# A change to a kernel

A Trainium2 kernel in Tile. Each change is traced through the code before it is run; then its result is given, and at the end why.

## The inputs

From the reference program:

~~~python
D_MODEL = 1024
BATCH = 1
SEQ = 256
DEPTH = 2
GRID_W = 64
HEAD_DIM = 64
ROPE_THETA = 10000.0
NEG_INF = -1e30
LN_EPS = 1e-5
A_HEADS = 8
A_KV_HEADS = 2
A_WINDOW = 128
A_BLOCK = 128
B_HEADS = 8
B_KH = 8
B_KW = 16
B_QW = 16
C_HEADS = 4
C_VDIM = 2 * HEAD_DIM
C_BLOCK = 128
D_WIDTH = 512
D_BLOCKS = 8
D_CONV = 4
LRU_C = 8.0
N_BRANCH = 4
BRANCH_W = 512
PEER_HEADS = 8
PEER_KEYS = 128
PEER_N = PEER_KEYS * PEER_KEYS
PEER_QDIM = 256
PEER_TOPK = 16
PEER_CHUNK = 128
ALPHA = (2.0 * DEPTH) ** 0.25
BETA = (8.0 * DEPTH) ** -0.25
A_Q = A_HEADS * HEAD_DIM
A_KV = A_KV_HEADS * HEAD_DIM
B_QKV = B_HEADS * HEAD_DIM
C_QK = C_HEADS * 2 * HEAD_DIM
C_V = C_HEADS * C_VDIM
GATE_COLS = N_BRANCH * D_MODEL
IN_SPLITS = (A_Q, A_KV, A_KV, B_QKV, B_QKV, B_QKV, C_QK, C_QK, C_V, D_WIDTH, D_WIDTH, GATE_COLS)
IN_COLS = A_Q + 2 * A_KV + 3 * B_QKV + 2 * C_QK + C_V + 2 * D_WIDTH + GATE_COLS
kernel_name = 'hybrid_gated_encoder'
~~~

The reference program's inputs, by name, type and shape:

~~~text
x: float32 [1, 256, 1024]
c: float32 [1, 1024]
w_ada: float32 [2, 1024, 6144]
b_ada: float32 [2, 6144]
w_in: float32 [2, 1024, 8960]
b_gate: float32 [2, 4096]
a_sink: float32 [2, 8]
b_rpb: float32 [2, 8, 15, 31]
c_lambda: float32 [2, 4, 64]
c_norm_g: float32 [2, 512]
d_conv_w: float32 [2, 4, 512]
d_conv_b: float32 [2, 512]
d_wa: float32 [2, 2, 8, 64, 64]
d_ba: float32 [2, 2, 512]
d_wx: float32 [2, 2, 8, 64, 64]
d_bx: float32 [2, 2, 512]
d_lam: float32 [2, 2, 512]
w_branch: float32 [2, 4, 512, 1024]
w_out: float32 [2, 1024, 1024]
ln_g: float32 [2, 2, 1024]
ln_b: float32 [2, 2, 1024]
p_wq: float32 [2, 1024, 2048]
p_subkeys: float32 [2, 8, 2, 128, 128]
p_u: float32 [2, 16384, 1024]
p_v: float32 [2, 16384, 1024]
~~~

## The kernel

This version passes the check below. Parts that the changes do not touch are left out, as marked.

~~~python
import math
from collections import deque
from contextlib import ExitStack
from itertools import cycle
import numpy as np
import concourse.bass as bass
import concourse.tile as tile
from concourse import mybir
F32 = mybir.dt.float32
F32R = mybir.dt.float32r
BF = mybir.dt.bfloat16
F16 = mybir.dt.float16
I32 = mybir.dt.int32
U32 = mybir.dt.uint32
AF = mybir.ActivationFunctionType
OP = mybir.AluOpType
AX = mybir.AxisListType.X
DEPTH, T, D = 2, 256, 1024
NC8 = 8
ALPHA = (2.0 * DEPTH) ** 0.25
EPS = 1e-5
NEG = -1e30
NAREA = 3
NCAND = 4 * 16 + 12 * 4
LATE = 320 + DEPTH * 384
VLAST = 3
GSCALE = 4096.0
P_BADA, P_BG, P_LNG, P_LNB = 0, 96, 160, 192
P_NG, P_CW, P_CB, P_BA, P_BX, P_LAM = 224, 232, 264, 272, 288, 304
NPRM = 320
C_ID, C_PERM, C_IOTA, C_COS, C_SIN, C_MA, C_MB = 0, 128, 256, 384, 640, 896, 1152
NCST = 1216
AQ, AK, AV, BQ, BK, BV, CQ, CK, CV, DX, DG, GATE = 0, 4, 5, 6, 10, 14, 18, 22, 26, 30, 34, 38
ADA = [n for m in range(8) for n in (8 + m, m)] + list(range(16, 48))
class Background:
    def __init__(self, width):
        self.active, self.pending = [None] * width, deque()
    def add(self, make):
        self.pending.append(make)
    def step(self, lane):
        if self.active[lane] is None:
            if not self.pending:
                return None
            self.active[lane] = self.pending.popleft()(lane)
        try:
            return next(self.active[lane])
        except StopIteration:
            self.active[lane] = None
            return 0.0
    def round(self):
        return any([self.step(i) is not None for i in range(len(self.active))])
    def run(self, budget):
        while budget > 0:
            c = self.step(0)
            if c is None:
                return 0.0
            budget -= c
        return -budget
class InOrder:
    def __init__(self, tc, engine):
        self.tc, self.engine = tc, engine
    def __getattr__(self, name):
        f = getattr(self.engine, name)
        return lambda *a, **k: self.tc.keep_in_program_order(f(*a, **k))
class Job:
    def __init__(self, src=None, mm=None, post=None, func=None, pre=None):
        self.src, self.mm, self.post, self.func, self.pre = src, mm, post, func, pre
        self.ready, self.hooks, self.area, self.split = False, [], False, None
def hybrid_encoder(tc, A, stop=None, dump=None):
    nc = tc.nc
    es = ExitStack()
    with es:
        pass
        pp = es.enter_context(tc.tile_pool(name="persist", bufs=1))
        big = es.enter_context(tc.tile_pool(name="big", bufs=1))
        hp = es.enter_context(tc.tile_pool(name="hp", bufs=1))
        st = es.enter_context(tc.tile_pool(name="stream", bufs=2))
        wk = es.enter_context(tc.tile_pool(name="work", bufs=2))
        dr = es.enter_context(tc.tile_pool(name="dram", bufs=1, space=bass.MemoryType.DRAM))
        ps = es.enter_context(tc.tile_pool(name="psum", bufs=1, space=bass.MemoryType.PSUM))
        _body(tc, nc, A, pp, big, hp, st, wk, ps, dr, stop, dump)
def _body(tc, nc, A, pp, big, hp, st, wk, ps, dr, stop, dump):
    V, S, PE = nc.vector, nc.scalar, nc.tensor
    VB, SB = InOrder(tc, V), InOrder(tc, S)
    def bank(k, shape, dt=F32, name="bk"):
        return ps.tile(shape, dt, name=f"{name}{k}", tag=f"k{k}")
    prm = pp.tile([128, NPRM], F32, name="prm")
    nc.sync.dma_start(prm, A["prm"])
    xd = dr.tile([128, NC8, T], F32, name="xd")
    mods = [pp.tile([128, 48], F32, name=f"mods{l}") for l in range(DEPTH)]
    sink = pp.tile([128, 16], F32, name="sink")
    lam = pp.tile([128, DEPTH], F32, name="lamv")
    cst = pp.tile([128, 896], F32, name="cst")
    ident, perm, iota = (cst[:, o:o + 128] for o in (C_ID, C_PERM, C_IOTA))
    cos, sin = cst[:, C_COS:C_COS + T], cst[:, C_SIN:C_SIN + T]
    mska = pp.tile([128, 2, 128], BF, name="mska")
    mskb = pp.tile([128, 64], BF, name="mskb")
    idbf = pp.tile([128, 128], BF, name="idbf")
    iota16 = pp.tile([128, 128], F16, name="iota16")
    ones = pp.tile([128, 1], F32, name="ones")
    sp2 = pp.tile([128, 16], F32, name="sp2")
    spn = pp.tile([128, 16], F32, name="spn")
    hba = pp.tile([128, 32], F32, name="hba")
    hbg = pp.tile([128, 64], F32, name="hbg")
    fold = pp.tile([128, 2, 2, NC8], F32, name="fold")
    opsc = pp.tile([128, NC8], F32, name="opsc")
    state = {"left": [], "leaving": []}
    def make_cact(parts=(0, 1)):
        if 0 in parts:
            one = wk.tile([1, 128], F32, name="onerow", tag="t1k", bufs=5)
            V.memset(one, 1.0)
            state["crow"] = one, []
            for k in range(2):
                c = wk.tile([1, 512], F32, name="crow", tag=f"e{k}", bufs=1)
                th = wk.tile([1, 512], F32, name="silu", tag="pts", bufs=2)
                S.dma_start(c, A["c"][:, k * 512:(k + 1) * 512])
                S.activation(th, c, AF.Tanh, scale=0.5)
                V.scalar_tensor_tensor(c, th, 1.0, c, op0=OP.add, op1=OP.mult)
                state["crow"][1].append(c)
        if 1 in parts:
            one, cs = state["crow"]
            cact = wk.tile([128, D], F32, name="cact", tag="cx", bufs=1)
            for k in range(2):
                p = bank(4 + k, [128, 512], name="cb")
                PE.matmul(p, one, cs[k], start=True, stop=True)
                S.activation(cact[:, k * 512:(k + 1) * 512], p, AF.Copy, scale=0.5)
            state["cact"] = cact
    make_cact()
    def late_setup():
        nc.sync.dma_start(cst, A["cst"][:, :896])
        late = state["raws"][:, NAREA * D:]
        tmp = late[:, :320]
        nc.sync.dma_start(tmp, A["cst"][:, 896:])
        for t, n in ((sink, "a_sink"),):
            nc.sync.dma_start(t, bass.AP(tensor=A[n].tensor, offset=A[n].offset, ap=[[0, 128], [1, 16]]))
        V.tensor_copy(mska, tmp[:, :256].rearrange("p (a b) -> p a b", a=2))
        V.tensor_copy(mskb, tmp[:, 256:])
        V.tensor_copy(idbf, ident)
        V.tensor_copy(iota16, iota)
        V.memset(ones, 1.0)
        V.tensor_scalar(hba, prm[:, P_BA:P_BA + 32], 0.5, None, op0=OP.mult)
        V.tensor_scalar(hbg, prm[:, P_BG:P_BG + 64], 0.5, None, op0=OP.mult)
        lt = late[:, 320:320 + DEPTH * 256].rearrange("p (l a b d) -> p l a b d", l=DEPTH, a=2, b=2)
        nc.sync.dma_start(lt.rearrange("p l a b d -> p (l a b d)"),
                          bass.AP(tensor=A["c_lambda"].tensor, offset=A["c_lambda"].offset, ap=[[0, 128], [1, DEPTH * 256]]))
        d2 = late[:, 320 + DEPTH * 256:].rearrange("p (a d) -> p a d", d=64)
        V.tensor_tensor(d2, lt.rearrange("p l a b d -> p (l a) b d")[:, :, 0], lt.rearrange("p l a b d -> p (l a) b d")[:, :, 1], op=OP.mult)
        s4 = wk.tile([128, DEPTH, 2], F32, name="lams", tag="tiny")
        V.tensor_reduce(s4.rearrange("p l a -> p (l a)"), d2, AX, OP.add)
        e4 = wk.tile([128, DEPTH, 2], F32, name="lame", tag="tiny")
        S.activation(e4, s4, AF.Exp)
        for l in range(DEPTH):
            V.tensor_tensor(lam[:, l:l + 1], e4[:, l, 0:1], e4[:, l, 1:2], op=OP.subtract)
            V.tensor_scalar(lam[:, l:l + 1], lam[:, l:l + 1], 0.8 - 0.6 * math.exp(-0.3 * l), None, op0=OP.add)
        lm = prm[:, P_LAM:P_LAM + 16]
        w = wk.tile([128, 6, 16], F32, name="sp", tag="tiny")
        V.tensor_scalar(w[:, 0], lm, -1.0, None, op0=OP.mult)
        V.tensor_tensor(w[:, 1], w[:, 0], lm, op=OP.min)
        S.activation(w[:, 1], w[:, 1], AF.Exp)
        V.tensor_scalar(w[:, 2], w[:, 1], 2.0, None, op0=OP.add)
        V.reciprocal(w[:, 3], w[:, 2])
        V.tensor_tensor(w[:, 2], w[:, 1], w[:, 3], op=OP.mult)
        V.tensor_tensor(w[:, 3], w[:, 2], w[:, 2], op=OP.mult)
        V.tensor_scalar(w[:, 4], w[:, 3], 2.0 / 19, 2.0 / 17, op0=OP.mult, op1=OP.add)
        for k in (15, 13, 11, 9, 7, 5, 3, 1):
            V.tensor_tensor(w[:, 4], w[:, 4], w[:, 3], op=OP.mult)
            V.tensor_scalar(w[:, 4], w[:, 4], 2.0 / k, None, op0=OP.add)
        V.tensor_tensor(w[:, 4], w[:, 4], w[:, 2], op=OP.mult)
        V.scalar_tensor_tensor(w[:, 5], w[:, 0], 0.0, w[:, 4], op0=OP.max, op1=OP.add)
        V.tensor_scalar(sp2, w[:, 5], 2.0, None, op0=OP.mult)
        V.tensor_scalar(spn, w[:, 5], -4.0, None, op0=OP.mult)
    bgs = dict(attn=Background(2), tail=Background(1), lru=Background(1), small=Background(1), topk=Background(1))
    def drain():
        drain_small()
        drain_small()
        while any([b.round() for b in bgs.values()]):
            pass
    def drained(b):
        while b.round():
            pass
    def drain_small():
        for make in state["left"]:
            bgs["small"].add(make)
        state["left"], state["leaving"] = state["leaving"], []
        drained(bgs["small"])
    def split_hi(hi, src, scale=1.0):
        return S.activation(hi, src, AF.Copy, scale=scale)
    def split_lo(lo, src, hi):
        return V.tensor_tensor(lo, src, hi.bitcast(F32), op=OP.subtract)
    def prod(out, whi, wlo, xhi, xlo, n, start=True, stop=True):
        for c in range(n):
            PE.matmul(out, wlo(c), xhi(c), start=start and c == 0, stop=False)
            PE.matmul(out, whi(c), xlo(c), start=False, stop=False)
            PE.matmul(out, whi(c), xhi(c), start=False, stop=stop and c == n - 1)
    def ada_load(l, i, buf, k=None):
        if k is None:
            nc.sync.dma_start(buf.rearrange("p a b -> p (a b)"), A["w_ada"][l, i])
        else:
            with behind(state["load"]):
                nc.sync.dma_start(buf[:, k], A["w_ada"][l, i, :, k * D:(k + 1) * D])
    def ada_sum(l, i, buf, ks=(0, 1)):
        for k in ks:
            n = ADA[2 * i + k]
            V.tensor_tensor_reduce(out=buf[:, k], in0=buf[:, k], in1=state["cact"], scale=1.0,
                                   scalar=prm[:, P_BADA + 48 * l + n:P_BADA + 48 * l + n + 1],
                                   op0=OP.mult, op1=OP.add, accum_out=mods[l][:, n:n + 1])
    def mains(ks):
        state["banks"] = cycle(ks)
    def main_bank(shape, name):
        return bank(next(state["banks"]), shape, name=name)
    def new_chunks(name):
        return big.tile([128, 8, T], F32, name=name, tag="gB2")
    def new_areas(tag, more=0):
        state["areas"] = big.tile([128, NAREA, 2, NC8, 128], F32R, name="areas", tag="gB0")
        state["raws"] = big.tile([128, NAREA * D + more], F32, name="raws", tag=tag)
    def area_load(i, j):
        nc.sync.dma_start(state["raws"][:, i * D:(i + 1) * D], j.src)
    def area_split(i, j):
        raw = state["raws"][:, i * D:(i + 1) * D].rearrange("p (c m) -> p c m", c=NC8)
        j.split = state["areas"][:, i, 0], state["areas"][:, i, 1]
        split_hi(j.split[0], raw)
        split_lo(j.split[1], raw, j.split[0])
    def behind(*ins):
        es = ExitStack()
        for i in ins:
            es.enter_context(tc.issue_after(i.ins))
        return es
    def new_h():
        hi = hp.tile([128, NC8, T], F32R, name="hhi", tag="hhi")
        lo = hp.tile([128, NC8, T], F32R, name="hlo", tag="hlo")
        return hi, lo
    def stats(r, m, direct):
        if m == 0:
            state["ss"] = wk.tile([128, 2, T], F32, name="lnss", tag="pts", bufs=2)
            state["rs"] = [r]
            S.activation(state["ss"][:, 1], r, AF.Square)
            return
        ss = state["ss"]
        sq = wk.tile([128, T], F32, name="sq", tag="t1k", bufs=5)
        S.activation(sq, r, AF.Square)
        if m < NC8 - direct:
            V.tensor_tensor(ss[:, 0], state["rs"][0], r, op=OP.add)
            state["rs"] = [ss[:, 0]]
        else:
            state["rs"].append(r)
        state["stats_end"] = V.tensor_tensor(ss[:, 1], ss[:, 1], sq, op=OP.add)
    def rsqrt(y, hv):
        w = wk.tile([128, 2, 2], F32, name="newton", tag="newton")
        V.tensor_scalar(w[:, 0].bitcast(I32), hv.bitcast(I32), -0.5, float(0x5f3759df - 2 ** 31 - 2 ** 22), op0=OP.mult, op1=OP.add)
        for k in range(3):
            for t in range(2):
                V.scalar_tensor_tensor(w[:, 1, t:t + 1], w[:, 0, t:t + 1], w[:, 0, t:t + 1], hv[:, t:t + 1], op0=OP.mult, op1=OP.mult)
            V.scalar_tensor_tensor(w[:, 0] if k < 2 else y, w[:, 1], 1.5, w[:, 0], op0=OP.subtract, op1=OP.mult)
    def bcast_col(out, col):
        PE.transpose(out, col.to_broadcast([128, 128]), ident)
    def norm(r, emit):
        with behind(state["stats_end"]):
            split_los(split_his(nsplit + 1 + sum(j.area for j in srcs[nsplit:nsplit + NAREA])))
        stp = bank(7, [128, 2, 2], name="lnst")
        for i, xs in enumerate((state["rs"], [state["ss"][:, 1]])):
            for k, x in enumerate(xs):
                for t in range(2):
                    PE.matmul(stp[:, i, t:t + 1], x[:, t * 128:(t + 1) * 128], ones, start=i == k == t == 0, stop=k == len(xs) - 1,
                              skip_group_check=True)
        w = wk.tile([128, 4, 2], F32, name="lnw", tag="lnw")
        V.tensor_scalar(w[:, 0], stp[:, 0], -1.0 / D, None, op0=OP.mult)
        V.tensor_scalar(w[:, 1], stp[:, 1], 1.0 / D, EPS, op0=OP.mult, op1=OP.add)
        for t in range(2):
            V.scalar_tensor_tensor(w[:, 2, t:t + 1], w[:, 0, t:t + 1], w[:, 0, t:t + 1], w[:, 1, t:t + 1], op0=OP.mult, op1=OP.subtract)
        V.tensor_scalar(w[:, 3], w[:, 2], -0.5, EPS / 2, op0=OP.mult, op1=OP.max)
        rs = wk.tile([128, 2, 2], F32, name="rs", tag="rs")
        rsqrt(rs[:, 0], w[:, 3])
        V.tensor_tensor(rs[:, 1], w[:, 0], rs[:, 0], op=OP.mult)
        b = [bank(6 + i, [128, T], name="lnb") for i in range(2)]
        for i in range(2):
            for t in range(2):
                bcast_col(b[i][:, t * 128:(t + 1) * 128], rs[:, i, t:t + 1])
        for ms in ((0,), (1, 2), (3, 4), (5, 6), (7,)):
            for i, op in enumerate((OP.mult, OP.add)):
                for m in ms:
                    V.tensor_tensor(r[:, m], r[:, m], b[i], op=op)
            for m in ms:
                emit(m)
    def norm_to_h(r, hi, lo, sc, sh, g, b):
        V.tensor_scalar(fold[:, 1, 0], g, ALPHA, None, op0=OP.mult)
        V.tensor_scalar(fold[:, 1, 1], b, ALPHA, None, op0=OP.mult)
        V.tensor_scalar(opsc, sc, 1.0, None, op0=OP.add)
# ... lines 288 to 291 left out
        def emit(m):
            h = wk.tile([128, T], F32, name="hf", tag="t1k", bufs=5)
            S.activation(h, r[:, m], AF.Identity, scale=fold[:, 0, 0, m:m + 1], bias=fold[:, 0, 1, m:m + 1])
            marks["hi"] = split_hi(hi[:, m], h)
            marks["lo"] = split_lo(lo[:, m], h, hi[:, m])
# ... lines 297 to 303 left out
    def areas_of(js, before, n):
        for i, j in enumerate(js[:NAREA]):
            j.area = True
            before[n].hooks.append(lambda i=i, j=j: area_load(i, j))
            before[n + 1 + i].hooks.append(lambda i=i, j=j: area_split(i, j))
    def start_chunk(m):
        ada_sum(0, m, state["ada"][:, m])
        if m == 0:
            state["h"] = new_h()
        hi, lo = state["h"]
        x = state["x"][:, m]
        V.tensor_scalar(opsc[:, m:m + 1], mods[0][:, 8 + m:9 + m], 1.0, None, op0=OP.add)
        h = wk.tile([128, T], F32, name="hf", tag="t1k", bufs=5)
        S.activation(h, x, AF.Identity, scale=opsc[:, m:m + 1], bias=mods[0][:, m:m + 1])
        split_hi(hi[:, m], h)
        split_lo(lo[:, m], h, hi[:, m])
    def start_x():
# ... lines 321 to 324 left out
        state["ada"] = big.tile([128, 8, 2, D], F32, name="ada0", tag="gA")
# ... lines 326 to 332 left out
    def start_end():
        x = state["x"]
        S.activation(x, x, AF.Copy, scale=ALPHA)
        S.dma_start(xd, x)
    def layer(l):
        pv = lambda o, w=1: prm[:, o:o + w]
        def mix_begin():
            m = big.tile([128, 64, T], F32, name="mixA", tag="gA")
            state["m"] = m
            state["bh"] = (big.tile([128, 24, T], F32R, name="mixB0", tag="gB0"), big.tile([128, 8, T], F32R, name="mixB2", tag="gB2"))
            mains((0, 1, 5))
            mf = m.rearrange("p a b -> p (a b)")
            state["wblk"] = mf[:, 55 * 256:63 * 256].rearrange("p (k j) -> p k j", k=16)
            nc.sync.dma_start(state["wblk"], A["d_w"][l])
            state["dxp"] = mf[:, 34 * 256:34 * 256 + 4 * 260].rearrange("p (c t) -> p c t", c=4)
            V.memset(state["dxp"][:, :, 0:2], 0.0)
            V.memset(state["dxp"][:, :, 258:259], 0.0)
        def w_in_job(n, post):
            def mm(hi, lo):
                out = main_bank([128, T], name="main")
                state["out"] = out
                xh, xl = state["h"]
                prod(out, lambda c: hi[:, c], lambda c: lo[:, c], lambda c: xh[:, c], lambda c: xl[:, c], NC8)
                return out
            return Job(src=A["w_in"][l, n], mm=mm, post=post)
        def rope_post(n, slot, scale):
            def post(out):
                raw = wk.tile([128, T], F32, name="ropex", tag="t1k", bufs=5)
                S.activation(raw, out, AF.Copy, scale=scale)
                def gen(lane):
                    yield 0.0
                    rot = bank(2, [128, T], name="rot")
                    PE.matmul(rot, perm, raw, start=True, stop=True)
                    dst = state["m"][:, slot]
                    V.tensor_tensor(dst, raw, cos, op=OP.mult)
                    t2 = wk.tile([128, T], F32, name="ropet", tag="t1k", bufs=5)
                    V.tensor_tensor(t2, rot, sin, op=OP.mult)
                    V.tensor_tensor(dst, dst, t2, op=OP.add)
                state["leaving"].append(gen)
            return post
        def copy_post(slot, scale=1.0):
            def post(out):
                S.activation(state["m"][:, slot], out, AF.Copy, scale=scale)
            return post
        def v_post(dst):
            def post(out):
                raw = wk.tile([128, T], F32, name="vx", tag="t1k", bufs=5)
                S.activation(raw, out, AF.Copy)
                def gen(lane):
                    yield 0.0
                    p = bank(2, [128, 2, 128], name="vt")
                    for t in range(2):
                        PE.transpose(p[:, t], raw[:, t * 128:(t + 1) * 128], ident)
                    V.tensor_copy(dst(), p)
                state["leaving"].append(gen)
            return post
        def vdst(slot, n, k):
            def f():
                v = state["m"][:, slot:slot + n].rearrange("p a b -> p (a b)").rearrange("p (t e) -> p t e", t=2)
                return v[:, :, k * 128:(k + 1) * 128]
            return f
        def vtok(slot, n):
            return state["m"][:, slot:slot + n].rearrange("p a b -> p (a b)").rearrange("p (t e) -> p t e", t=2)
        def bchunk(a, k):
            k = 16 * a + k
            return state["bh"][0][:, k] if k < 24 else state["bh"][1][:, k - 24]
        def bsplit(src, k):
            split_hi(bchunk(0, k), src)
            split_lo(bchunk(1, k), src, bchunk(0, k))
        def to_keys(e, lane):
            pt = bank(3 + lane, [128, 2, T], name="pt")
            for t in range(2):
                for kc in range(2):
                    PE.transpose(pt[:, kc, t * 128:(t + 1) * 128], e[:, t, kc * 128:(kc + 1) * 128], ident)
            S.activation(e, pt, AF.Copy)
            return e
        def e_tile(lane, g):
            if lane == 0:
                return wk.tile([128, 2, T], F32, name="e", tag=f"e{g}", bufs=1)
            return wk.tile([128, 2, T], F32, name="e", tag="pts", bufs=2)
        def scores(s, q, k, pb, mask):
            for t in range(2):
                PE.matmul(s[:, t], q[pb:pb + 64, t * 128:(t + 1) * 128], k[pb:pb + 64], start=True, stop=mask is None)
                if mask is not None:
                    mask(s, t)
        def mask_a(s, t):
            PE.matmul(s[:, t, 128 * (1 - t):128 * (2 - t)], idbf, mska[:, t], start=False, stop=True)
        def mask_b(s, t):
            PE.matmul(s[:, t].rearrange("p (a b) -> p a b", a=4), idbf, mskb[:, None, :].to_broadcast([128, 4, 64]), start=False, stop=True)
        def pair(lane, branch, c):
# ... lines 423 to 425 left out
            for g in range(2):
# ... lines 427 to 437 left out
                w = wk.tile([128, 5, 2], F32, name="aw", tag=f"aw{lane}", bufs=2)
                e = e_tile(lane, g)
                if branch == 0:
                    V.tensor_reduce(w[:, 0], s, AX, OP.max)
                    V.tensor_scalar(w[:, 1], w[:, 0], sink[:, 8 * l + h:8 * l + h + 1], -1.0, op0=OP.max, op1=OP.mult)
                    for t in range(2):
                        S.activation(e[:, t], s[:, t], AF.Exp, bias=w[:, 1, t:t + 1], accum_out=w[:, 2, t:t + 1])
                    S.activation(w[:, 3], w[:, 1], AF.Exp, bias=sink[:, 8 * l + h:8 * l + h + 1])
                else:
                    for t in range(2):
                        V.tensor_tensor_reduce(out=e[:, t], in0=s[:, t], in1=state["bias"][:, t, h], scale=1.0, scalar=-3e38,
                                               op0=OP.add, op1=OP.max, accum_out=w[:, 0, t:t + 1])
                    V.tensor_scalar(w[:, 1], w[:, 0], -1.0, None, op0=OP.mult)
                    for t in range(2):
                        S.activation(e[:, t], e[:, t], AF.Exp, bias=w[:, 1, t:t + 1], accum_out=w[:, 2, t:t + 1])
                yield 1.0
                if branch == 0:
                    V.tensor_tensor(w[:, 2], w[:, 2], w[:, 3], op=OP.add)
                V.reciprocal(w[:, 4], w[:, 2])
                for t in range(2):
                    V.tensor_scalar(e[:, t], e[:, t], w[:, 4, t:t + 1], None, op0=OP.mult)
                yield 0.6
                yield 0.0
                pts.append(to_keys(e, lane))
                yield 0.9
            for kc in range(2):
                for g in range(2):
                    PE.matmul(o[64 * g:64 * g + 64], vsl[g](kc), pts[g][:, kc], start=kc == 0, stop=kc == 1)
            bsplit(o, 4 * branch + c)
        def load_bias():
            b = state["m"][:, 39:55].rearrange("p a b -> p (a b)").rearrange("p (t h k) -> p t h k", h=8, t=2)
            state["bias"] = b
            for t in range(2):
                nc.sync.dma_start(b[:, t].rearrange("p h k -> p (h k)"), A["rpb"][l, t])
        def head_c(lane, c):
            m = state["m"]
            e = []
            w = wk.tile([128, 2, 5, 2], F32, name="cw", tag="cw", bufs=2)
            for g in range(2):
                s = bank(3 + g, [128, 2, T], name="s")
                scores(s, m[:, 13 + c], m[:, 17 + c], 64 * g, None)
                V.tensor_reduce(w[:, g, 0], s, AX, OP.max)
                V.tensor_scalar(w[:, g, 1], w[:, g, 0], -1.0, None, op0=OP.mult)
                e.append(e_tile(c % 2, g))
                for t in range(2):
                    S.activation(e[g][:, t], s[:, t], AF.Exp, bias=w[:, g, 1, t:t + 1], accum_out=w[:, g, 2, t:t + 1])
            yield 1.8
            V.reciprocal(w[:, :, 4], w[:, :, 2])
            V.tensor_scalar(w[:, 1, 4], w[:, 1, 4], lam[:, l:l + 1], -1.0, op0=OP.mult, op1=OP.mult)
            for t in range(2):
                V.tensor_scalar(e[1][:, t], e[1][:, t], w[:, 1, 4, t:t + 1], None, op0=OP.mult)
                V.scalar_tensor_tensor(e[0][:, t], e[0][:, t], w[:, 0, 4, t:t + 1], e[1][:, t], op0=OP.mult, op1=OP.add)
# ... lines 490 to 492 left out
            def tail(lane):
                yield 0.0
                o = bank(6 + c % 2, [128, T], name="oc")
                for kc in range(2):
                    PE.matmul(o, vtok(26, 4)[:, kc, 128 * c:128 * c + 128], pts[:, kc], start=kc == 0, stop=kc == 1)
                od = m[:, 13 + c]
                S.activation(od, o, AF.Copy)
                sq = wk.tile([128, T], F32, name="sqc", tag="t1k", bufs=5)
                S.activation(sq, o, AF.Square)
                yield 0.7
                stc = bank(2, [128, 2], name="stc")
                for t in range(2):
                    PE.matmul(stc[:, t:t + 1], sq[:, t * 128:(t + 1) * 128], ones, start=True, stop=True)
                ms = wk.tile([128, 2, 2], F32, name="msc", tag="cms", bufs=2)
                V.tensor_scalar(ms[:, 0], stc, 0.5 / 128, EPS / 2, op0=OP.mult, op1=OP.add)
# ... lines 508 to 513 left out
                ng = wk.tile([128, 1], F32, name="ngc", tag="cng", bufs=2)
# ... lines 515 to 560 left out
        jobs.append(Job(func=mix_begin))
        first = len(jobs)
        for c in range(4):
            def dxpost(out, c=c):
                S.activation(state["dxp"][:, c, 2:2 + T], out, AF.Copy)
# ... lines 566 to 568 left out
        jobs.append(Job(func=lambda: bgs["lru"].add(lru)))
# ... lines 570 to 573 left out
        def a_ready():
            for c in range(4):
                bgs["attn"].add(lambda lane, c=c: pair(lane, 0, c))
# ... lines 577 to 587 left out
                def b_ready():
                    drained(bgs["lru"])
                    load_bias()
                    for c in range(4):
                        bgs["attn"].add(lambda lane, c=c: pair(lane, 1, c))
# ... lines 593 to 597 left out
        begin_areas.append([j for j in jobs[first:] if j.src is not None])
        def gate_post(k):
            def post(out):
                S.activation(state["gt"][:, k], out, AF.Tanh, scale=0.5, bias=hbg[:, 32 * l + k:32 * l + k + 1])
            return post
        def gates_begin():
            state["gt"] = big.tile([128, 32, T], F32, name="mixG", tag="gB1")
        jobs.append(Job(func=gates_begin))
# ... lines 606 to 608 left out
                def c_ready():
                    drained(bgs["attn"])
                    def heads(lane):
                        for c in range(4):
                            yield from head_c(lane, c)
                            yield 0.0
                    bgs["attn"].add(heads)
                jobs.append(Job(func=c_ready))
        def merge_begin():
            drain()
            state["mx"] = new_h()
            state["r"] = state["m"][:, 5:13]
            nc.sync.dma_start(state["r"], xd)
        jobs.append(Job(func=merge_begin))
        def branch_job(m, half):
            def mm(hi, lo):
                out = main_bank([128, 2, T], name="main")
                for b in range(2):
                    o = 4 * (2 * half + b)
                    prod(out[:, b], lambda c: hi[:, 4 * b + c], lambda c: lo[:, 4 * b + c],
                         lambda c: bchunk(0, o + c), lambda c: bchunk(1, o + c), 4)
                return out
            def post(out):
                gt = state["gt"].rearrange("p (b m) t -> p b m t", m=NC8)[:, 2 * half:2 * half + 2, m]
                tag = "pts" if half else f"e{m % 2}"
                t = wk.tile([128, 2, T], F32, name="gm", tag=tag, bufs=2 if half else 1)
                V.scalar_tensor_tensor(t, gt, 1.0, out, op0=OP.add, op1=OP.mult)
                if half == 0:
                    state["acc"] = t
                else:
                    V.tensor_tensor(t, t, state["acc"], op=OP.add)
                    acc = wk.tile([128, T], F32, name="gacc", tag="t1k", bufs=5)
                    V.tensor_tensor(acc, t[:, 0], t[:, 1], op=OP.add)
                    xh, xl = state["mx"]
                    split_hi(xh[:, m], acc, scale=0.5)
                    V.scalar_tensor_tensor(xl[:, m], acc, 0.5, xh[:, m].bitcast(F32), op0=OP.mult, op1=OP.subtract)
# ... lines 645 to 648 left out
        def stage(i):
            buf = state["m"][:, 55:63].rearrange("p (a b) c -> p a (b c)", a=2)
            ada_load(l, 8 + i // 2, buf, i % 2)
        def staged(i):
            buf = state["m"][:, 55:63].rearrange("p (a b) c -> p a (b c)", a=2)
            ada_sum(l, 8 + i // 2, buf, (i % 2,))
# ... lines 655 to 658 left out
        def out_begin():
            new_areas("gB1")
            sk = new_chunks("subk").rearrange("p a (b c) -> p (a b) c", b=2)
            nc.sync.dma_start(sk, A["subk"][l])
            state["sk"] = sk
        def out_job(m):
            def mm(hi, lo):
                out = main_bank([128, T], name="main")
                xh, xl = state["mx"]
                prod(out, lambda c: hi[:, c], lambda c: lo[:, c], lambda c: xh[:, c], lambda c: xl[:, c], NC8)
                return out
            def post(out):
                r = state["r"][:, m]
                V.scalar_tensor_tensor(r, out, mods[l][:, 16 + m:17 + m], r, op0=OP.mult, op1=OP.add)
                stats(r, m, 1)
            return Job(src=A["w_out"][l, m], mm=mm, post=post)
# ... lines 675 to 680 left out
        def ln1():
            state["h"] = new_h()
            hi, lo = state["h"]
            norm_to_h(state["r"], hi, lo, mods[l][:, 32:40], mods[l][:, 24:32],
                      pv(P_LNG + 16 * l, 8), pv(P_LNB + 16 * l, 8))
        jobs.append(Job(func=ln1))
        def peer_begin():
            mains((0, 1, 5))
            state["GA"] = big.tile([128, 64, T], F32, name="GA", tag="gA")
            tk = big.tile([128, 8192], F32, name="topk", tag="gB1")
            o = 0
            def take(shape, dt=F32):
                nonlocal o
                n = int(np.prod(shape))
                a = tk[:, o:o + n]
                o += n
                if dt != F32:
                    a = a.bitcast(dt)
                if len(shape) == 2:
                    return a.rearrange("p (a b) -> p a b", a=shape[0])
                if len(shape) == 3:
                    return a.rearrange("p (a b c) -> p a b c", a=shape[0], b=shape[1])
                return a
# ... lines 704 to 715 left out
            ijg = wk.tile([128, 4, T, 2], F16, name="ijg", tag="cx", bufs=1)
# ... lines 717 to 721 left out
        jobs.append(Job(func=peer_begin))
        def top16(sets):
            for val, vals, idx, rep in sets:
                VB.max(vals[:, 0:8], val)
            for val, vals, idx, rep in sets:
                VB.match_replace(rep, vals[:, 0:8], val, -3e38)
            for val, vals, idx, rep in sets:
                VB.max(vals[:, 8:16], rep)
            for val, vals, idx, rep in sets:
                VB.max_index(idx[:, 0:8], vals[:, 0:8], val)
            for val, vals, idx, rep in sets:
                VB.max_index(idx[:, 8:16], vals[:, 8:16], rep)
        def scores_gen(k, q):
            def gen(lane):
                tk = state["tk"]
                yield 0.0
                sp = bank(2, [128, 2, 128], name="ssc")
                for t in range(2):
                    PE.matmul(sp[:, t], q[:, t * 128:(t + 1) * 128], state["sk"][:, k], start=True, stop=True)
                s = tk["s"][k]
                S.activation(s, sp, AF.Copy)
                def top(lane):
                    top16([(s[:, t], tk["sv"][t][:, k], tk["si"][:, 16 * t + k], tk["rep"][t]) for t in range(2)])
                    yield 2.05
                bgs["topk"].add(top)
            return gen
        def select_gen():
# ... lines 749 to 777 left out
            sm = wk.tile([128, 2, 16], F32, name="gsum", tag="tiny")
# ... lines 779 to 810 left out
        def slots(lo, hi):
            out = []
            for a, b, key in ((0, 64, "GA"), (64, 88, "GB0"), (88, 96, "GB2"), (96, 128, "GB1")):
                x, y = max(a, lo), min(b, hi)
                if x < y:
                    out.append(state[key][:, x - a:y - a])
            return out
        def weights_gen():
            NB = 4
# ... lines 820 to 822 left out
            def onehots(t0):
                a = wk.tile([128, 2, NB, 128], F16, name="oha", tag=f"e{t0 // NB % 2}", bufs=1)
                b = wk.tile([128, NB, 128], F16, name="ohb", tag="pts", bufs=2)
                V.tensor_tensor(view(a[:, 0]), cols, per_token("iT", t0), op=OP.is_equal)
                V.tensor_tensor(view(b), cols, per_token("jT", t0), op=OP.is_equal)
                V.tensor_tensor(view(a[:, 1]), view(a[:, 0]), per_token("gL", t0), op=OP.mult)
                V.tensor_tensor(view(a[:, 0]), view(a[:, 0]), per_token("gH", t0), op=OP.mult)
                return a, b
            state["GB0"] = big.tile([128, 24, T], F32, name="GB0", tag="gB0")
            state["GB2"] = big.tile([128, 8, T], F32, name="GB2", tag="gB2")
            state["GB1"] = big.tile([128, 32, T], F32, name="GB1", tag="gB1")
# ... lines 834 to 860 left out
        def topk_all(lane):
            yield from select_gen()
            yield from weights_gen()
        def wq_job(k):
            def mm(hi, lo):
                out = main_bank([128, T], name="main")
                xh, xl = state["h"]
                prod(out, lambda c: hi[:, c], lambda c: lo[:, c], lambda c: xh[:, c], lambda c: xl[:, c], NC8)
                return out
            def post(out):
                q = wk.tile([128, T], F32, name="qf", tag="t1k", bufs=5)
                S.activation(q, out, AF.Copy)
                state["leaving"].append(scores_gen(k, q))
                if k == 15:
                    drain_small()
                    drain_small()
                    bgs["topk"].add(topk_all)
# ... lines 878 to 881 left out
        def u_job(j):
            def mm(hi, lo):
                out = main_bank([128, T], name="main")
                xh, xl = state["h"]
                prod(out, lambda c: hi[:, c], lambda c: lo[:, c], lambda c: xh[:, c], lambda c: xl[:, c], NC8)
                return out
            def post(out):
                while j >= 64 and state["GB0"] is None:
                    bgs["topk"].step(0)
                dst = slots(j, j + 1)[0][:, 0]
                n = state["tok"]
                if n:
                    t = wk.tile([128, T], F32, name="gel", tag="t1k", bufs=5)
                    S.activation(t[:, :n], out[:, :n], AF.Gelu_apprx_tanh)
                    if n < T:
                        S.activation(dst[:, n:], out[:, n:], AF.Gelu_apprx_tanh)
                    V.tensor_tensor(dst[:, :n], dst[:, :n], t[:, :n], op=OP.mult)
                else:
                    S.activation(dst, out, AF.Gelu_apprx_tanh)
                state["jc"] = j + 1
# ... lines 902 to 904 left out
        def v_begin():
            drain()
            state["acc4"] = [bank(k, [128, 2, T], name="vacc") for k in range(4)]
        jobs.append(Job(func=v_begin))
        def v_job(j):
            def pre():
                src = slots(j, j + 1)[0][:, 0]
                tag = ("e0", "e1", "pts", "pts")[j % 4]
                w = wk.tile([128, 2, T], F32R, name="wv", tag=tag, bufs=2 if tag == "pts" else 1)
                split_hi(w[:, 0], src)
                split_lo(w[:, 1], src, w[:, 0])
                state["wv", j] = w[:, 0], w[:, 1]
            def three(m, hi, lo, wh, wl, first, last):
                o = state["acc4"][m // 2][:, m % 2]
                PE.matmul(o, hi[:, m], wl, start=first and m % 2 == 0, stop=False, skip_group_check=True)
                PE.matmul(o, lo[:, m], wh, start=False, stop=False, skip_group_check=True)
                PE.matmul(o, hi[:, m], wh, start=False, stop=last, skip_group_check=True)
            def mm(hi, lo):
                held.append((hi, lo) + state.pop(("wv", j)))
                if j < 128 - VLAST:
                    for m in range(NC8):
                        three(m, *held[-1], j == 0, False)
                    held.clear()
                elif j == 127:
                    for m in range(NC8):
                        for i, x in enumerate(held):
                            three(m, *x, False, i == VLAST - 1)
            return Job(src=A["p_v"][l, j], mm=mm, pre=pre)
        held = []
        def load_r():
            r = new_chunks("r2")
            new_areas("gA")
            nc.sync.dma_start(r, xd)
            state["r"] = r
        vjobs = []
        todo = [(l, 20 + i) for i in range(4)] + ([(l + 1, i) for i in range(8)] if l + 1 < DEPTH else [])
        def vstage(i, k):
            if k == 0:
                state["ada", i % 2] = hp.tile([128, 2, D], F32, name="adav", tag=("hhi", "hlo")[i % 2])
            ada_load(*todo[i], state["ada", i % 2], k)
        for j in range(128):
            vjobs.append(v_job(j))
            jobs.append(vjobs[-1])
            if j in (1, 3):
                vjobs[-1].hooks.append(lambda j=j: make_cact((j // 2,)))
            if j == 110:
                jobs.append(Job(func=load_r))
        for i in range(len(todo)):
            for k in range(2):
                vjobs[10 * i + 5 * k].hooks.append(lambda i=i, k=k: vstage(i, k))
                vjobs[10 * i + 5 * k + 4].hooks.append(lambda i=i, k=k: ada_sum(*todo[i], state["ada", i % 2], (k,)))
        if l + 1 < DEPTH:
            state["vjobs"] = vjobs
        def ln2():
            r = state["r"]
            gq = wk.tile([128, NC8], F32, name="gq", tag="gq", bufs=1)
            V.tensor_scalar(gq, mods[l][:, 40:48], 1.0 / GSCALE, None, op0=OP.mult)
            for m in range(NC8):
                V.scalar_tensor_tensor(r[:, m], state["acc4"][m // 2][:, m % 2], gq[:, m:m + 1], r[:, m],
                                       op0=OP.mult, op1=OP.add)
                stats(r[:, m], m, 2)
            g, b = pv(P_LNG + 16 * l + 8, 8), pv(P_LNB + 16 * l + 8, 8)
            if l + 1 < DEPTH:
                state["h"] = new_h()
                hi, lo = state["h"]
                norm_to_h(r, hi, lo, mods[l + 1][:, 8:16], mods[l + 1][:, 0:8], g, b)
            else:
                def emit(m):
                    S.activation(r[:, m], r[:, m], AF.Identity, scale=g[:, m:m + 1], bias=b[:, m:m + 1])
                    nc.sync.dma_start(A["out"][:, m], r[:, m])
                norm(r, emit)
        jobs.append(Job(func=ln2))
    jobs.append(Job(func=start_x))
    for m in range(NC8):
        jobs.append(Job(func=lambda m=m: start_chunk(m)))
    jobs.append(Job(func=start_end))
    jobs.append(Job(func=late_setup))
# ... lines 982 to 984 left out
        j.area = True
# ... lines 986 to 990 left out
    srcs = [j for j in jobs if j.src is not None]
    nload = nsplit = 0
    NRAW, LOOK = 3, 2
    def load(n):
        nonlocal nload
        while nload < min(n, len(srcs)):
            j = srcs[nload]
            if not j.area:
                j.raw = st.tile([128, NC8, 128], F32, name="raw", tag="raw", bufs=NRAW)
                state["load"] = nc.sync.dma_start(j.raw.rearrange("p a b -> p (a b)"), j.src)
            nload += 1
    def split_his(n):
        nonlocal nsplit
        lows = []
        while nsplit < min(n, len(srcs)):
            j = srcs[nsplit]
            if not j.area:
                load(nsplit + 1)
                hi = st.tile([128, NC8, 128], F32R, name="whi", tag="whi", bufs=LOOK + 1)
                lo = st.tile([128, NC8, 128], F32R, name="wlo", tag="wlo", bufs=LOOK + 1)
                split_hi(hi, j.raw)
                lows.append((lo, j.raw, hi))
                j.split = (hi, lo)
            nsplit += 1
        return lows
    def split_los(lows):
        for x in lows:
            split_lo(*x)
        ahead = 0
        n = nsplit
        while ahead < NRAW and n < len(srcs):
            ahead += not srcs[n].area
            n += 1
        load(n)
# ... lines 1025 to 1027 left out
    for i, j in enumerate(jobs):
# ... lines 1029 to 1041 left out
        if nxt.pre is not None:
            nxt.pre()
            nxt.ready = True
        with behind(*state.get("behind", ())):
            lows = split_his(k + 1 + LOOK)
            if lows:
                state["behind"] = ()
        hi, lo = j.split
        for f in j.hooks:
            f()
        for name in ("lru", "attn", "tail"):
            bgs[name].round()
        over = bgs["topk"].run(1.6 - over)
        split_los(lows)
        out = j.mm(hi, lo)
        if j.post is not None:
            last = lambda p=j.post, o=out: p(o)
        k += 1
    if last is not None:
        last()
    if dump is not None:
        dump(state)
def _consts():
    ident = np.eye(128, dtype=np.float32)
    perm = np.zeros((128, 128), np.float32)
    for m in range(128):
        perm[m + 32 if m % 64 < 32 else m - 32, m] = 1.0
    iota = np.broadcast_to(np.arange(128, dtype=np.float32), (128, 128))
    inv = (1.0 / (np.float32(10000.0) ** (np.arange(0, 64, 2, dtype=np.float32) / np.float32(64)))).astype(np.float32)
    ang = np.arange(T, dtype=np.float32)[:, None] * inv[None, :]
    p = np.arange(128)
    cos = np.cos(ang).astype(np.float32)[:, p % 32].T
    sin = np.sin(ang).astype(np.float32)[:, p % 32].T * np.where(p % 64 < 32, -1.0, 1.0).astype(np.float32)[:, None]
    q, k = np.arange(128)[:, None], np.arange(128)[None, :]
    ma = np.concatenate([np.where(k <= q, 0.0, NEG), np.where(k >= q, 0.0, NEG)], axis=1).astype(np.float32)
    qc, kc = q % 64, np.arange(64)[None, :]
    c0 = np.clip(qc - 8, 0, 48)
    mb = np.where((kc >= c0) & (kc < c0 + 16), 0.0, NEG).astype(np.float32)
    return np.ascontiguousarray(np.concatenate([ident, perm, iota, cos, sin, ma, mb], axis=1).astype(np.float32))
def _cols(a, n):
    return a.reshape(-1, n, 128).transpose(2, 0, 1).reshape(128, -1)
def _blocks(w):
    L, K, N = w.shape
    return np.ascontiguousarray(w.reshape(L, K // 128, 128, N // 128, 128).transpose(0, 3, 2, 1, 4)).reshape(L, N // 128, 128, K)
def layout(i):
    i = {k: np.asarray(v) for k, v in i.items()}
    heads = [c + 4 * g for c in range(4) for g in range(2)]
    o = {}
    o["x"] = np.ascontiguousarray(i["x"][0].T.reshape(8, 128, T).transpose(1, 0, 2))
    o["c"] = np.ascontiguousarray(i["c"])
    o["prm"] = np.ascontiguousarray(np.concatenate([
        _cols(i["b_ada"], 48), _cols(i["b_gate"], 32), _cols(i["ln_g"], 8), _cols(i["ln_b"], 8),
        _cols(i["c_norm_g"], 4), _cols(i["d_conv_w"], 4), _cols(i["d_conv_b"], 4),
        _cols(i["d_ba"], 4), _cols(i["d_bx"], 4), _cols(i["d_lam"], 4)], axis=1))
    o["cst"] = _consts()
    o["a_sink"] = np.ascontiguousarray(i["a_sink"])
    o["c_lambda"] = np.ascontiguousarray(i["c_lambda"])
    a = i["w_ada"].transpose(0, 2, 1).reshape(DEPTH, 48, 128, D)[:, ADA].reshape(DEPTH, 24, 2, 128, D)
    o["w_ada"] = np.ascontiguousarray(a.transpose(0, 1, 3, 2, 4)).reshape(DEPTH, 24, 128, 2 * D)
    w = i["w_in"]
    wa = w[:, :, :512].reshape(DEPTH, D, 8, 64)[:, :, heads].reshape(DEPTH, D, 512)
# ... lines 1103 to 1124 left out
def kernel(**inputs):
    import concourse.bacc as bacc
    from concourse.bass_utils import run_bass_kernel_spmd
    arrays = layout(inputs)
    nc = bacc.Bacc("TRN2", target_bir_lowering=False, num_devices=1)
    aps = {n: nc.dram_tensor(f"in_{n}", a.shape, mybir.dt.from_np(a.dtype), kind="ExternalInput").ap() for n, a in arrays.items()}
    aps["out"] = nc.dram_tensor("out_x", (128, NC8, T), F32, kind="ExternalOutput").ap()
    with tile.TileContext(nc) as tc:
        hybrid_encoder(tc, aps)
    r = run_bass_kernel_spmd(nc, [{f"in_{n}": a for n, a in arrays.items()}], core_ids=[0])
    y = r.results[0]["out_x"]
    return np.ascontiguousarray(y.transpose(1, 0, 2).reshape(D, T).T).reshape(1, T, D)
~~~

## The check

Each version is built for the chip and then run in the instruction-level simulator with its race detector on. The run must end, and the outputs must be finite and agree with the reference within bounds. A version can fail by a data race, a semaphore race, a deadlock, NaN or inf, wrong values, a read of memory that it has not written, or a refusal by the build. The simulator fills memory that was never written with NaN and refuses most reads of bytes that still belong to an earlier tile. Tile gives a tile its slot at its first write; tiles of one tag take their slots in the order in which the code first writes them, while other ready work may be reordered; a deadlock over slots is found when the kernel is built. The race detector takes semaphore waits and drains, with what follows from them, as order. Queue order serves between TensorE's matmuls and transposes, except in the row-tile case below; on another engine it does not order a compute instruction's write after an earlier compute instruction's read, whatever the distance. It also counts as data races, when nothing orders them, two engines on one PSUM bank and 32-partition quadrant, reads included; two matmuls from different row tiles of one tiling mode into one bank and quadrant; and two Pool instructions in which different Q7 cores both read or both write the same 16 partitions, the cores being counted from each operand's start partition. A wait on an engine's compute instruction covers its earlier compute instructions. Most reads of SBUF or PSUM bytes last written under another tensor's name are refused, padding included.

## Change 1, to the kernel above

~~~diff
--- before.py
+++ after.py
@@ -28,7 +28,7 @@
 P_BADA, P_BG, P_LNG, P_LNB = 0, 96, 160, 192
 P_NG, P_CW, P_CB, P_BA, P_BX, P_LAM = 224, 232, 264, 272, 288, 304
 NPRM = 320
-C_ID, C_PERM, C_IOTA, C_COS, C_SIN, C_MA, C_MB = 0, 128, 256, 384, 640, 896, 1152
+C_ID, C_IOTA, C_COS, C_SIN, C_MASK = 0, 128, 256, 512, 768
 NCST = 1216
 AQ, AK, AV, BQ, BK, BV, CQ, CK, CV, DX, DG, GATE = 0, 4, 5, 6, 10, 14, 18, 22, 26, 30, 34, 38
 ADA = [n for m in range(8) for n in (8 + m, m)] + list(range(16, 48))
@@ -90,8 +90,8 @@
     mods = [pp.tile([128, 48], F32, name=f"mods{l}") for l in range(DEPTH)]
     sink = pp.tile([128, 16], F32, name="sink")
     lam = pp.tile([128, DEPTH], F32, name="lamv")
-    cst = pp.tile([128, 896], F32, name="cst")
-    ident, perm, iota = (cst[:, o:o + 128] for o in (C_ID, C_PERM, C_IOTA))
+    cst = pp.tile([128, C_MASK], F32, name="cst")
+    ident, iota = (cst[:, o:o + 128] for o in (C_ID, C_IOTA))
     cos, sin = cst[:, C_COS:C_COS + T], cst[:, C_SIN:C_SIN + T]
     mska = pp.tile([128, 2, 128], BF, name="mska")
     mskb = pp.tile([128, 64], BF, name="mskb")
@@ -127,10 +127,10 @@
             state["cact"] = cact
     make_cact()
     def late_setup():
-        nc.sync.dma_start(cst, A["cst"][:, :896])
+        nc.sync.dma_start(cst, A["cst"][:, :C_MASK])
         late = state["raws"][:, NAREA * D:]
         tmp = late[:, :320]
-        nc.sync.dma_start(tmp, A["cst"][:, 896:])
+        nc.sync.dma_start(tmp, A["cst"][:, C_MASK:])
         for t, n in ((sink, "a_sink"),):
             nc.sync.dma_start(t, bass.AP(tensor=A[n].tensor, offset=A[n].offset, ap=[[0, 128], [1, 16]]))
         V.tensor_copy(mska, tmp[:, :256].rearrange("p (a b) -> p a b", a=2))
@@ -357,17 +357,16 @@
             return Job(src=A["w_in"][l, n], mm=mm, post=post)
         def rope_post(n, slot, scale):
             def post(out):
-                raw = wk.tile([128, T], F32, name="ropex", tag="t1k", bufs=5)
-                S.activation(raw, out, AF.Copy, scale=scale)
+                dst = state["m"][:, slot]
+                rot = wk.tile([128, T], F32, name="ropet", tag="t1k", bufs=5)
+                S.activation(dst, out, AF.Copy, scale=scale)
+                for a, b in ((0, 32), (32, 0), (64, 96), (96, 64)):
+                    nc.sync.dma_start(rot[a:a + 32], dst[b:b + 32])
                 def gen(lane):
                     yield 0.0
-                    rot = bank(2, [128, T], name="rot")
-                    PE.matmul(rot, perm, raw, start=True, stop=True)
-                    dst = state["m"][:, slot]
-                    V.tensor_tensor(dst, raw, cos, op=OP.mult)
-                    t2 = wk.tile([128, T], F32, name="ropet", tag="t1k", bufs=5)
-                    V.tensor_tensor(t2, rot, sin, op=OP.mult)
-                    V.tensor_tensor(dst, dst, t2, op=OP.add)
+                    V.tensor_tensor(dst, dst, cos, op=OP.mult)
+                    V.tensor_tensor(rot, rot, sin, op=OP.mult)
+                    V.tensor_tensor(dst, dst, rot, op=OP.add)
                 state["leaving"].append(gen)
             return post
         def copy_post(slot, scale=1.0):
@@ -945,8 +944,8 @@
         for j in range(128):
             vjobs.append(v_job(j))
             jobs.append(vjobs[-1])
-            if j in (1, 3):
-                vjobs[-1].hooks.append(lambda j=j: make_cact((j // 2,)))
+            if j in (1, 5):
+                vjobs[-1].hooks.append(lambda j=j: make_cact((0 if j == 1 else 1,)))
             if j == 110:
                 jobs.append(Job(func=load_r))
         for i in range(len(todo)):
@@ -1063,9 +1062,6 @@
         dump(state)
 def _consts():
     ident = np.eye(128, dtype=np.float32)
-    perm = np.zeros((128, 128), np.float32)
-    for m in range(128):
-        perm[m + 32 if m % 64 < 32 else m - 32, m] = 1.0
     iota = np.broadcast_to(np.arange(128, dtype=np.float32), (128, 128))
     inv = (1.0 / (np.float32(10000.0) ** (np.arange(0, 64, 2, dtype=np.float32) / np.float32(64)))).astype(np.float32)
     ang = np.arange(T, dtype=np.float32)[:, None] * inv[None, :]
@@ -1077,7 +1073,7 @@
     qc, kc = q % 64, np.arange(64)[None, :]
     c0 = np.clip(qc - 8, 0, 48)
     mb = np.where((kc >= c0) & (kc < c0 + 16), 0.0, NEG).astype(np.float32)
-    return np.ascontiguousarray(np.concatenate([ident, perm, iota, cos, sin, ma, mb], axis=1).astype(np.float32))
+    return np.ascontiguousarray(np.concatenate([ident, iota, cos, sin, ma, mb], axis=1).astype(np.float32))
 def _cols(a, n):
     return a.reshape(-1, n, 128).transpose(2, 0, 1).reshape(128, -1)
 def _blocks(w):
~~~

### Trace

**Step 1. The hunks.**
- Constants: `C_PERM`, `C_MA` and `C_MB` go; `C_ID, C_IOTA, C_COS, C_SIN, C_MASK = 0, 128, 256, 512, 768`.
- `cst` shrinks from 896 to 768 fp32 columns in `persist`, and `perm` is gone.
- `late_setup` loads `:C_MASK` into `cst` and `C_MASK:` into `tmp`.
- `rope_post`: `raw`, the `perm` matmul into bank 2 and `t2` go. The scaled output is written to `state["m"][:, slot]`, four SBUF-to-SBUF DMAs on `nc.sync` fill `rot` (tag `t1k`, 5 slots), and the vector work is done in place.
- `make_cact` hooks move from v jobs 1 and 3 to v jobs 1 and 5 (tags `t1k`, `e0`, `e1`, `pts`, `cx`; banks 4 and 5).
- `_consts` drops `perm` from the array and the concatenation.

**Step 2. Do the constants still line up?**
The widths are ident 128, iota 128, cos 256, sin 256, ma 256 and mb 64, in total 1088. Their offsets are 0, 128, 256, 512 and 768, then ma and mb together. `A["cst"][:, 768:]` is 320 columns, and `tmp = late[:, :320]` is 320. `NCST = 1216` no longer equals 1088, but `o["cst"] = _consts()` takes the array's own shape and no printed line reads `NCST`. The remaining printed uses, `ident`, `iota`, `cos` and `sin`, are cut from the new offsets.

**Step 3. Is the DMA rotation the same permutation?**
The matrix had `perm[m + 32 if m % 64 < 32 else m - 32, m] = 1.0`, so output row m takes row m+32 for m in 0..31 and 64..95, else row m-32. The pairs (0,32), (32,0), (64,96), (96,64) give rows 0..31 from 32..63, 32..63 from 0..31, 64..95 from 96..127 and 96..127 from 64..95. All 128 rows of `rot` are written, and `sin` still carries the sign. Both sides are fp32, so no cast is needed, and HWDGE may issue a plain copy. Source and destination step partitions in dim 0 only.

**Step 4. Are the in-place writes ordered?**
`V.tensor_tensor(dst, dst, cos, op=OP.mult)` overwrites what the DMAs read. Each DMA is an access of `m` that Tile traces, so the multiply gets a wait on all four completions. The DMAs in turn wait on the `S.activation`. The multiply of `rot` follows the four writes. All vector operands start at partition 0, so no quadrant mismatch arises. `rot` and `dst` are in SBUF, and bank 2 merely loses a user.

**Step 5. Can `t1k` with five slots jam?**
Before, each rope held `raw` from post to gen and then took `t2` as well. Now it holds one tile, `rot`, from post to gen. The peak per rope falls from two tiles to one, so this tag is under less pressure. The sync queue now carries DMAs that wait on ScalarE, but those activations depend only on already issued main matmuls. `dst` is written earlier than before; the slot numbers of the rope jobs are in left-out lines, so no conflict can be shown from them.

**Step 6. Who reads `cact` and when is it made?**
Old hooks: `j // 2` for j = 1 and 3 gives parts 0 and 1, so the new `cact` existed by v job 3. New hooks: part 0 at j = 1 and part 1 at j = 5. Part 1 is where `state["cact"] = cact` happens.
The readers among the v jobs are set by `vjobs[10 * i + 5 * k + 4].hooks.append(... ada_sum(...))`. For i=0, k=0 that is v job 4. For i=0, k=1 it is v job 9. For i=1, k=0 it is v job 14. The last in layer 0 (i=11, k=1) is job 119.
The main loop runs `for f in j.hooks: f()` as each job with a source passes, in job order. So at v job 4 `ada_sum` runs with `in1=state["cact"]`, and job 5's hook has not yet run. Which tile does it get?

**Step 7. What is `state["cact"]` at v job 4?**
In layer 0 it is the tile from the opening `make_cact()`, `wk.tile([128, D], ..., tag="cx", bufs=1)`. Between that and the v jobs, `peer_begin` makes `ijg = wk.tile([128, 4, T, 2], F16, name="ijg", tag="cx", bufs=1)`. Tag `cx` has a single slot, so `ijg` needs the first `cact` released. Printed code assigns `state["cact"]` only in part 1 of `make_cact`, so the name still points at the old tile.
Before the change the last read of the old `cact` came before `ijg`, and job 4 read the fresh one. Now the old tile has one more accessor, placed after `ijg` in program order.

**Step 8. Does that produce a stale read or a cycle?**
Tile emits one release per tile, dependent on all its accessors. So the old `cact` is released only after job 4's `tensor_tensor_reduce`, and `ijg`, next on the single slot, cannot be written before that.
The reduce writes and reads `buf[:, k]`, the `adav` tile with tag `hhi`. It is loaded by `vstage` at v job 0 into the slot held by the `hi` that `wq_job` and `u_job` matmuls read. That slot frees only after the last `u_job` matmul.
Those matmuls take banks 0, 1 and 5 in turn, and each bank frees when its post has read it. For j >= 64 the post first runs the `topk` work until `state["GB0"]` is set, so late posts write GB tiles and, when `n` is nonzero, multiply `dst` by `t`. `weights_gen` and the selection, partly left out, are what fill those buffers. The token buffer made in `peer_begin` is `ijg`; its fill lines are left out.
Independently of them, the hooks follow `v_begin`'s `drain()`, which issues all remaining selection and weight work earlier, and VectorE runs it in its queue before the reduce. The v job itself needs the slots from `slots(j, j + 1)`, finished by that work.
So `ijg` waits for the reduce, the reduce waits for `hhi`, `hhi` waits for the u jobs and the weight phase, and these wait for `ijg`. Step 7's question is thus closed by the release rule rather than by a stale read: the old tile keeps its bytes, and the slot order cannot be satisfied.

**Step 9. The rest of the moved hook.**
Part 0 leaves `onerow` and the `e0`, `e1` rows alive until j = 5. `v_job.pre` uses `e0` for j % 4 == 0 and `e1` for j % 4 == 1. Iteration 1's hooks run after `nxt.pre()`, so how the rows fall against later `wv` tiles now matters: `wv` of jobs 4 and 5 take `e0` and `e1` by their `pre`, run at iterations 3 and 4, before the matmuls in iteration 5 that read the rows `cs[k]`. `wv` of job 4 then needs the row in `e0` released, which part 1 does at iteration 5, while part 1's matmuls sit behind job 4's matmuls on the PE in program order. That is a second wait against program order; with the old j = 3, the hook at iteration 3 also followed `pre` of job 4, so this one's reading depends on PE reordering and is weaker.

**Step 10. Weighing.**
The rope and constant changes hold up. The cact hook at job 5 comes after its first reader at job 4, which stretches the old `cx` tile across `ijg` in a one-slot tag. That cycle is independent of timing, so the build should report a deadlock over slots. A refusal of a stale read would be the runner-up, had the slot been handed over.

Verdict before the run: it deadlocks (chance of passing: 4 in 100).

### Result

The version deadlocked.

~~~text
DeadlockException: Deadlock detected!
Tile ngc_18185 (needed by I-18186, InstTensorScalarPtr from kernel.py::514) is waiting for a slot of tag 'cng' of pool 'work' (bufs=2); all of that tag's slots are held by ngc_17735, ngc_17977.
Tile raws_14683 (needed by I-15027, InstDMACopy from kernel.py::217) is waiting for a slot of tag 'gA' of pool 'big' (bufs=1); all of that tag's slots are held by GA_4409.
Tile ijg_4411 (needed by I-6244, InstActivation from kernel.py::64) is waiting for a slot of tag 'cx' of pool 'work' (bufs=1); all of that tag's slots are held by cact_106.
Tile ijg2_6573 (needed by I-6574, InstMatmult from kernel.py::802) is waiting for a slot of tag 'k2' of pool 'psum' (bufs=1); all of that tag's slots are held by ijg2_6240.
Tile gel_6624 (needed by I-6625, InstActivation from kernel.py::894) is waiting for a slot of tag 't1k' of pool 'work' (bufs=5); all of that tag's slots are held by gel_6366, gel_6416, gel_6471, gel_6526, gel_6566.
Tile main5_6744 (needed by I-6745, InstMatmult from kernel.py::192) is waiting for a slot of tag 'k5' of pool 'psum' (bufs=1); all of that tag's slots are held by main5_6599.
Tile main0_6799 (needed by I-6800, InstMatmult from kernel.py::192) is waiting for a slot of tag 'k0' of pool 'psum' (bufs=1); all of that tag's slots are held by main0_6639.
Tile whi_6773 (needed by I-6775, InstActivation from kernel.py::187) is waiting for a slot of tag 'whi' (without tag= or offset=, a tile's tag is its name) of pool 'stream' (bufs=3); all of that tag's slots are held by whi_6628, whi_6668, whi_6723.
Tile main1_6854 (needed by I-6855, InstMatmult from kernel.py::192) is waiting for a slot of tag 'k1' of pool 'psum' (bufs=1); all of that tag's slots are held by main1_6694.
Tile raw_6797 (needed by I-6798, InstDMACopy from kernel.py::999) is waiting for a slot of tag 'raw' (without tag= or offset=, a tile's tag is its name) of pool 'stream' (bufs=3); all of that tag's slots are held by raw_6637, raw_6692, raw_6742.
[cut]
~~~

## Trying a fix

Steps 6 to 8 found it: `ijg_4411` waits for tag `cx` (bufs=1), held by `cact_106`, because v job 4's `ada_sum` still reads that tile while part 1 comes at job 5. Part 1 must precede job 4's hook; job 3, its former place, supplies that.

~~~diff
--- before.py
+++ after.py
@@ -945,5 +945,5 @@
             vjobs.append(v_job(j))
             jobs.append(vjobs[-1])
-            if j in (1, 5):
+            if j in (1, 3):
                 vjobs[-1].hooks.append(lambda j=j: make_cact((0 if j == 1 else 1,)))
             if j == 110:
~~~

Part 1 now sets `state["cact"]` one job before the first `ada_sum` hook, so `cact_106` has no reader after `ijg` and the slot order of `cx`, `e0`, `e1` and `pts` is that of the passing kernel. The remaining risk is the rope part: each post now writes its slot of `state["m"]` earlier, and the slot numbers are left out. Tile orders the four DMAs and `t1k` holds fewer tiles, so a second fault is unlikely. Chance of passing: 91 in 100.

The patched version passed the check.

The run confirms that moving part 1 back to v job 3 clears the slot deadlock and that the rope and constant parts pass with it; the patched version was not run on a chip. The patch cures the fault and gives up only the later place of that hook. The one line serves both layers, since each layer's v jobs get these hooks, and the code shows no other place to mend.

## Why change 1 failed

The deciding rule comes from how Tile releases slots: a one-slot tag passes to its next tile only after the last accessor of the tile that holds it, wherever in the program that accessor stands. The message shows the tile of the opening `make_cact()` as the holder.

Before the change, part 1 at v job 3 rebound `state["cact"]` ahead of the first `ada_sum` hook, so no read of the old tile came after the token buffer of `peer_begin`.

On a chip. The build stops while the instructions are being ordered, so no program exists and nothing reaches a chip.

The trace in hindsight. Steps 6 to 8 decided it. The message confirms the pair of tiles that they named.

Step 9's second wait is not tested on its own by these runs. With j = 3, `pre` of job 4 also runs before the hook of part 1, but part 1's matmuls are then issued ahead of job 4's matmuls, so the patched version shares only half of that pattern. The printed part of the message does not name the `e0` or `e1` rows.

Step 8's links through the token buffer's fill rest on left-out lines. Its claim that "VectorE runs it in its queue before the reduce" rests on program order alone, which does not bind other ready work; the `hhi` slot is what ties the reduce to the u jobs.

To carry over. When a hook that rebinds a shared name is moved later, list every hook that reads the name by job number, and check whether a reader now lands on the old tile while a later tile that needs the same slot must be written before that reader can run.
